# A change to a kernel

A Trainium2 kernel in raw Bass for eight cores. Each change is traced through the code before it is run; then its result is given, and at the end why.

## The inputs

From the reference program:

~~~python
D_MODEL = 1024
BATCH = 8
SEQ = 2048
DEPTH = 2
DEC_BATCH = 128
DEC_SEQ = 8
PAST_LEN = 16384
N_EVEN = (DEPTH + 1) // 2
N_ODD = DEPTH // 2
W_A = D_MODEL // 2
W_B = D_MODEL // 2
W_C = D_MODEL
CONV_A_WIDTH = 3
CONV_B_WIDTH = 31
POOL_WINDOWS = (2, 4, 8, 16)
N_POOL_GROUPS = len(POOL_WINDOWS)
POOL_GROUP = W_C // N_POOL_GROUPS
POOL_BUF = max(POOL_WINDOWS) - 1
PLE_DIM = 256
EVEN_SPLITS = (W_A, W_A, W_A, W_A, W_B, W_B, W_B)
IN_EVEN = sum(EVEN_SPLITS)
IN_ODD = 2 * W_C
EPS = 1e-6
def setup_inputs(seed: int = 0) -> dict:
    key = jax.random.key(seed)
    ks = jax.random.split(key, 24)
    f = jnp.float32
    n = lambda k, s, sc=1.0: (jax.random.normal(k, s, f) * sc).astype(f)
    return {
        "x_prompt": n(ks[0], (BATCH, SEQ, D_MODEL)),
        "x_sample": n(ks[1], (DEC_BATCH, DEC_SEQ, D_MODEL)),
        "state_conv_a": n(ks[2], (N_EVEN, DEC_BATCH, CONV_A_WIDTH - 1, W_A)),
        "state_conv_b": n(ks[3], (N_EVEN, DEC_BATCH, CONV_B_WIDTH - 1, W_B)),
        "state_pool": n(ks[4], (N_ODD, DEC_BATCH, POOL_BUF, W_C)),
        "p_prompt": n(ks[5], (DEPTH, BATCH, SEQ, PLE_DIM)),
        "p_sample": n(ks[6], (DEPTH, DEC_BATCH, DEC_SEQ, PLE_DIM)),
        "norm_g": 1.0 + n(ks[7], (DEPTH, D_MODEL), 0.02),
        "w_in_even": n(ks[8], (N_EVEN, D_MODEL, IN_EVEN), D_MODEL ** -0.5),
        "conv_a_w": n(ks[9], (N_EVEN, CONV_A_WIDTH, W_A), CONV_A_WIDTH ** -0.5),
        "conv_b_w": n(ks[10], (N_EVEN, CONV_B_WIDTH, W_B), CONV_B_WIDTH ** -0.5),
        "conv_b_bias": n(ks[11], (N_EVEN, W_B), 0.02),
        "ln_b_gamma": 1.0 + n(ks[12], (N_EVEN, W_B), 0.02),
        "ln_b_beta": n(ks[13], (N_EVEN, W_B), 0.02),
        "w_out_even": n(ks[14], (N_EVEN, W_A + W_B, D_MODEL), (W_A + W_B) ** -0.5),
        "w_in_odd": n(ks[15], (N_ODD, D_MODEL, IN_ODD), D_MODEL ** -0.5),
        "pool_map": n(ks[16], (N_ODD, N_POOL_GROUPS, POOL_GROUP, POOL_GROUP), POOL_GROUP ** -0.5),
        "pool_scale": 1.0 + n(ks[17], (N_ODD, W_C), 0.1),
        "w_out_odd": n(ks[18], (N_ODD, W_C, D_MODEL), W_C ** -0.5),
        "ple_proj": n(ks[19], (DEPTH, PLE_DIM, D_MODEL), PLE_DIM ** -0.5),
        "ple_gate": n(ks[20], (DEPTH, D_MODEL, D_MODEL), D_MODEL ** -0.5),
        "final_norm_g": 1.0 + n(ks[21], (D_MODEL,), 0.02),
    }
~~~

## The kernel

This version passes the check below. Parts that the changes do not touch are left out, as marked.

~~~python
import contextlib
import numpy as np
import concourse.bass as bass
import concourse.mybir as mybir
from concourse.bass_utils import run_bass_kernel_spmd
F32, BF16 = mybir.dt.float32, mybir.dt.bfloat16
ALU = mybir.AluOpType
AF = mybir.ActivationFunctionType
EPS = 1e-6
NCORES = 8
NSLOT = 4
GW = 612
PIECES = [("Fa0", 8), ("Fz0", 8), ("Fa1", 8), ("Fa2", 8), ("Fz1", 8), ("Fa3", 8)]
PIECES += [(f"A{half}{j}", 8) for j in range(4) for half in "ab"]
PIECES += [(f"O0{o}", 8) for o in range(4)] + [(f"G0{o}", 10) for o in range(4)]
PIECES += [(f"{n}{h * 2 + o}", k) for h in range(2) for n, k in (("U", 8), ("Z", 10)) for o in range(2)]
PIECES += [(f"O1{o}", 8) for o in range(4)] + [(f"G1{o}", 10) for o in range(4)]
CHUNKS = dict(PIECES)
OFFS = dict(zip([n for n, _ in PIECES], np.cumsum([0] + [128 * 256 * k for _, k in PIECES]).tolist()))
WTOTAL = sum(128 * 256 * k for _, k in PIECES)
class Unit:
    def __init__(self, kind, ti, npt):
        self.kind, self.ti = kind, ti
        self.S = kind == "S"
        self.T = 128 if self.S else 512
        self.first = not self.S and ti == 0
        self.last = self.S or ti == npt - 1
        self.odd = not self.S and ti % 2 == 1
        self.phase = 1 if self.S else ti // 2
    def v(self, ap):
        return ap.rearrange("p (s t) -> p s t", t=8) if self.S else ap
    def tap(self, ext, c, H, k):
        if not self.S:
            return ext[:, c, k:k + 512]
        L = H + 8
        return ext[:, c, 0:16 * L].rearrange("p (s l) -> p s l", l=L)[:, :, k:k + 8]
    def new(self, ext, c, H):
        return self.tap(ext, c, H, H)
def groups_of(it, un):
    st = it[0]
    if un.S:
        return {"N": 1, "F": 1, "C": 1, "A": 1, "ST": 1, "O": 1, "G": 2, "U": 1, "Z": 1, "M": 1}.get(st, 0)
    return {"N": 1, "F": 3, "C": 1, "A": 4, "ST": 2, "O": 1, "G": 2, "U4": 4, "U": 1, "Z": 1, "M": 1}.get(st, 0)
def master_plan(NPT):
    S = NPT
    P = [("P0", 0, 0)]
    def norm(u, i):
        return [("NR", u, (i, c)) for c in range(8)]
    def ys(u, *js):
        return [("Y", u, j) for j in js]
    def A(u, j):
        return [("A", u, j), ("AD", u, j)]
    def seq(text, **unit):
        out = []
        for word in text.split():
            st, u, j = word[:-2], unit[word[-2]], int(word[-1])
            out += A(u, j) if st == "A" else [(st, u, j)]
        return out
    def weave(*lists):
        out = []
        for n, it in enumerate(lists[0]):
            out.append(it)
            for other in lists[1:]:
                out += other[n:n + 1]
        for other in lists[1:]:
            out += other[len(lists[0]):]
        return out
    for t in range(NPT // 2):
# ... lines 69 to 74 left out
            P += q("Fa0 XCa0") + [("W4", 0, 0)] + [("X", b, n) for n in range(4)] + q("Fa1 XCa1") + [("N", b, 0)] + norm(b, 0)
            P += q("Fb0 Ca0 XCb0 Fb1 Ca1 XCb1 Fa2 Cb0 XCa2 Fb2 Cb1 XCb2 Fa3 Ca2 XCa3 Fb3 Cb2 XCb3 Aa0 Ca3 Ab0 Cb3")
            P += [("ST", a, 0), ("ST", b, 0)] + q("Aa1") + ys(a, 0) + q("Ab1") + ys(a, 1) + q("Aa2") + ys(a, 2) + q("Ab2") + ys(a, 3)
            P += q("Aa3") + ys(b, 0, 1) + q("Ab3") + ys(b, 2, 3)
        else:
            q = lambda text: seq(text, a=a, b=b, S=S)
            na, nb = norm(a - 2, 2), norm(a - 1, 2)
            P += na[:4] + q("Fa0 XCa0") + [("YS", a - 2, 0), ("N", a - 1, 2)] + na[4:] + q("FS0 XCS0") + [("YS", a - 2, 1)]
            P += q("Fa1") + nb[:4] + q("FS1 Ca0") + [("YS", a - 1, 0)] + q("XCa1 Fa2") + nb[4:] + q("CS0 XCS1 FS2 Ca1 XCa2") + [("YS", a - 1, 1)]
            P += q("Fa3 CS1 XCS2 FS3 Ca2 XCa3 CS2 XCS3 Aa0") + [("XL", b, 0)] + q("Ca3 AS0 CS3") + [("ST", a, 0), ("ST", S, 0)]
            P += q("Aa1") + ys(a, 0, 1) + q("AS1") + [("X", b, n) for n in range(4)] + [("N", b, 0)] + norm(b, 0) + ys(S, 0, 1)
            P += q("Fb0 XCb0 Fb1 XCb1 Aa2") + ys(a, 2, 3) + q("AS2 Cb0") + ys(S, 2, 3) + q("Ab2 Cb1 Fb2 XCb2 Fb3 XCb3 Ab0 Cb2 Ab1 Cb3")
            P += [("ST", b, 0)] + q("Aa3") + ys(b, 0) + q("AS3") + ys(b, 1) + q("Ab3") + ys(b, 2, 3)
        def block(st, l):
            one = lambda u: [(st, u, (l, c)) for c in range(2 if u == S else 8)]
            return one(a) + (one(S) if s else []), one(b)
        oa, ob = block("O", 0)
        ga, gb = block("G", 0)
        P += oa + ob + ([("SB", S, 0)] if more else []) + ga
        P += gb[:2] + [("N", a, 1)] + ([("N", S, 1)] if s else []) + weave(gb[2:], norm(a, 1), norm(S, 1) if s else [])
        P += [("UH", a, 0), ("U4", a, 0), ("N", b, 1)] + norm(b, 1) + [("Z", a, c) for c in range(4)]
        P += [("UH", b, 0), ("PL", a, 0), ("PL", a, 1)]
        if s:
            P += [("U", S, 0), ("Z", S, 0)]
        P += [("U4", b, 0)] + [("M", a, c) for c in range(4)]
        P += [("PL", S, 0)] if s else []
        P += [("Z", b, c) for c in range(4)] + [("UH", b, 1), ("PL", b, 0), ("PL", b, 1)]
        P += [("M", S, 0)] if s else []
        P += [("UH", a, 1)] + [("U", a, c) for c in range(4, 8)]
        P += [("M", b, c) for c in range(4)]
        P += [("U", S, 1)] if s else []
        P += [("UH", b, 2), ("PL", a, 2), ("PL", a, 3)]
        P += [("U", b, c) for c in range(4, 8)] + [("Z", a, c) for c in range(4, 8)]
        P += [("Z", S, 1), ("PL", S, 1)] if s else []
        P += [("UH", b, 3), ("PL", b, 2), ("PL", b, 3)]
        P += [("M", a, c) for c in range(4, 8)]
        P += [("M", S, 1)] if s else []
        oa, ob = block("O", 1)
        ga, gb = block("G", 1)
        P += [("Z", b, c) for c in range(4, 8)] + oa[:4] + [("M", b, c) for c in range(4, 8)] + oa[4:]
        if more:
            x = [("X", a + 2, n) for n in range(4)]
            P += ob[:4] + x[:2] + ob[4:] + x[2:] + [("X", S, n) for n in range(2)] + [("N", a + 2, 0), ("N", S, 0)] + ga
            P += weave(gb[:4], norm(a + 2, 0)) + [("N", a, 2)] + gb[4:] + norm(S, 0)
        else:
            P += ob + ga + gb[:2] + [("N", a, 2), ("N", S, 2)] + weave(gb[2:], norm(a, 2), norm(S, 2)) + [("N", b, 2)] + norm(b, 2)
    return P
def act_events(it, un):
    st, u, i = it
    if st == "X":
        return [("sqx", (u, i))]
    if st == "N":
        return [("ln", (u, i)), ("rr", (u, i))]
    if st == "F":
        return [("th", (u, i)), ("szb", (u, i))] + ([("nb", u)] if un.last and i == 3 else [])
    if st == "C":
        return [("xb", (u, i)), ("sqb", (u, i))]
    if st == "ST":
        return [("mean", u), ("lln", u), ("rs", u)]
    if st == "Y":
        return [("sy", (u, i))]
    if st == "A":
        return [("cgs", (u, i)), ("sza", (u, i)), ("a0", (u, i))]
    if st == "O":
        return [("hbO", (u, *i))]
    if st == "G":
        l, c = i
        top = 1 if un.S else 7
        return [("gth", (u, l, c))] + ([("sqG", (u, l, c - 1))] if c else []) + ([("sqG", (u, l, top))] if c == top else [])
    if st == "U4":
        return [("ue", (u, c)) for c in range(4)]
    if st == "U":
        return [("ue", (u, i))] + ([("npn", i)] if un.S else [])
    if st == "Z":
        return [("zs", (u, i))]
    return []
def dve_events(it, un):
    st, u, i = it
# ... lines 153 to 172 left out
    if st == "O":
        return [("hO", (u, *i))]
    if st == "G":
        return [("gt", (u, *i)), ("hG", (u, *i))]
    if st == "PL":
        out = []
        for p in (range(i * 2, i * 2 + 2) if un.S else (i,)):
            out += [("pl", (u, p, k)) for k in range(4 - p)] + ([("yh", (u, p))] if un.S else []) + [("yp", (u, p))]
            out += [("fx", (u, p, 0)), ("fx", (u, p, 1))] if un.first else []
        return out
    if st == "M":
        return [("ym", (u, c)) for c in (range(i * 4, i * 4 + 4) if un.S else (i,))]
    if st == "UH":
        return [("uh", (u, i))]
    return []
def build(NPT):
    S = NPT
    nc = bass.Bass("TRN2", target_bir_lowering=False)
    def din(name, shape):
        return nc.dram_tensor(name, list(shape), F32, kind="ExternalInput").ap()
    def dout(name, shape):
        return nc.dram_tensor(name, list(shape), F32, kind="ExternalOutput").ap()
    xp = din("xp", [NPT, 128, 8, 512]); xs = din("xs", [128, 8, 128])
# ... lines 196 to 198 left out
    PA = din("PA", [128, 4, 37]); PB = din("PB", [128, 8, 4]); w4 = din("w4", [128, 16, 8])
# ... lines 200 to 206 left out
    def sb(name, shape, dt=F32):
        return es.enter_context(nc.sbuf_tensor(name, list(shape), dt))
    ring = [sb(f"ring{i}", [128, 10 * 256], BF16) for i in range(NSLOT)]
    big = [sb(f"big{i}", [128, 8, 528]) for i in range(3)]
    hbf2 = [sb(f"hbf{i}", [128, 8, 512], BF16) for i in range(2)]
    ycat2 = [sb(f"ycat{i}", [128, 8, 512], BF16) for i in range(2)]
    pT2 = [sb(f"pT{i}", [128, 2, 512], BF16) for i in range(2)]
    glu2 = [sb(f"glu{i}", [128, 4, GW], BF16) for i in range(2)]
    szb2 = sb("szb2", [128, 8, 512], BF16)
# ... lines 216 to 222 left out
    rr2 = [sb(f"rr{i}", [128, 512]) for i in range(2)]
    dts = sb("dts", [128, 4, 528])
    dt_ = [dts[:, i, :] for i in range(4)]
    dt2 = [dts[:, 0:2, :], dts[:, 2:4, :]]
    et = [sb(f"et{i}", [128, 512]) for i in range(2)]
    qt = [sb(f"qt{i}", [128, 512]) for i in range(4)]
    xnt = [sb(f"xnt{i}", [128, 512]) for i in range(2)]
    sdt = sb("sdt", [128, 512])
    cst_sb = sb("cst_sb", [128, 96])
    pa = sb("pa", [128, 4, 37]); pb = sb("pb", [128, 8, 4])
    onesb = sb("onesb", [128, 128], BF16); c512 = sb("c512", [128, 128], BF16)
    hTs = sb("hTs", [128, 8, 128])
    hbfs = sb("hbfs", [128, 8, 128], BF16)
# ... lines 236 to 243 left out
    banks = [es.enter_context(nc.psum_tensor(f"bank{i}", [128, 512], F32)) for i in range(8)]
# ... lines 245 to 253 left out
    def bufs_of(u):
        b = Bufs()
        if u == S:
            b.hT, b.hbf, b.ycat, b.pT, b.szb = hTs, hbfs, ycats, pTs, szbs
            b.glu, b.cxe, b.ue, b.gl32, b.lnm, b.rr = glus, cxes, ues, gl32s[:], lnms, rrs
            b.sqx = ycats
        else:
            p, t = u % 2, u // 2
            b.hT = big[1] if p else big[2 * (t % 2)]
            b.hbf, b.ycat, b.pT, b.szb = hbf2[p], ycat2[p], pT2[p], szb2[:, 4 * p:4 * p + 4, :]
            b.glu, b.cxe, b.gl32, b.lnm, b.rr = glu2[p], cxe2[p], gl32, lnm2[p], rr2[p]
            b.ue = big[2 - 2 * (t % 2)][:, 4 * p:4 * p + 4, :]
            b.sqx = szb2 if u == 2 else b.hbf if u == 3 else b.ycat
        b.xb = b.ue
        b.lnr = b.rr
        b.xbb = b.ycat[:, 4:8, :]
        b.sq = b.ycat
        if u == 0:
            b.sqc = ues.bitcast(BF16)[:].rearrange("p a b -> p (a b)")[:, 0:2048].rearrange("p (j t) -> p j t", t=512)
        elif u == 2:
            b.sqc = ycat2[1][:, 4:8, :]
        else:
            b.sqc = glus if u == S else glu2[0]
        return b
    units = [Unit("P", t, NPT) for t in range(NPT)] + [Unit("S", NPT, NPT)]
    B = [bufs_of(u) for u in range(NPT + 1)]
    plan = master_plan(NPT)
# ... lines 281 to 286 left out
    pscv = lambda c: pb[:, c, 2:3]
    gv = lambda c, i: pb[:, c, (0, 1, 3)[i]:(0, 1, 3)[i] + 1]
    def pieces_of(it):
        st, u, i = it
        t = units[u].phase
        if st == "F":
            t = (t, 1 if t and units[u].odd else 0)
            return [(t, f"Fa{i}"), (t, f"Fz{i // 2}")]
        if st == "A":
            t = (t, 1 if t and units[u].odd and i < 2 else 0)
            return [(t, f"Aa{i}"), (t, f"Ab{i}")]
        if st == "U4":
            return [(t, "U0"), (t, "U1")]
        two = lambda name, c: [(t, f"{name}{2 * c}"), (t, f"{name}{2 * c + 1}")] if u == S else [(t, f"{name}{c // 2}")]
        if st in ("U", "Z"):
            return two(st, i)
        if st == "M":
            return two("Z", i)
        if st in ("O", "G"):
            return two(f"{st}{i[0]}", i[1])
        return []
    first_group = {}
    ng = 0
    for it in plan:
        first_group[it] = ng
        ng += groups_of(it, units[it[1]])
    table = {}
    def count(kind, key, by=1):
        table.setdefault(kind, {})
        table[kind][key] = by * (len(table[kind]) + 1)
# ... lines 317 to 323 left out
    def at(kind, *key):
        return table[kind][key if len(key) > 1 else key[0]]
    def last_group(it):
        return first_group[it] + groups_of(it, units[it[1]]) - 1
    load_no, loads, first_use, wlast = {}, [], [], []
# ... lines 329 to 336 left out
    NL = len(loads)
    def loads_of(it):
        return [load_no[key] for key in pieces_of(it)]
# ... lines 340 to 342 left out
        st, u, i = it
# ... lines 344 to 356 left out
    sp_plan, pool_plan, act_plan = [], [], []
    issued = 0
    for it in plan:
        st, u, i = it
# ... lines 361 to 375 left out
            elif u + 2 < S:
                pool_plan.append(("p", u + 2, 0))
        if st == "XC":
            sp_plan.append(("x4", u, i))
        if it == ("O", 0, (1, 0)):
            sp_plan += [("x", 2, 0), ("x", 2, 1)]
        if st == "XL":
            act_plan += [("x", u, 0), ("x", u, 1)]
        if st == "YS":
            act_plan.append(("y", u, i))
        if st == "NR" and i[0] == 2:
            if u == S:
                sp_plan += [("y", S, 0)] if i[1] == 7 else []
            elif u == 2 and i[1] in (3, 7):
                sp_plan.append(("y", u, i[1] // 4))
            elif u == 3 and i[1] % 2:
                sp_plan.append(("y", u, i[1] // 2))
        if it == ("F", S, 3):
            sp_plan.append(("nb_new",))
        if it == ("AD", S, 3):
            sp_plan.append(("na_s",))
        if it in (("Y", S, 3), ("PL", S, 0)):
            sp_plan.append(("stp", 0 if st == "Y" else 1))
        if it == ("U", S, 1):
# ... lines 400 to 404 left out
    def dma_kind(d):
        if d[0] == "w":
            return f"ring{d[1] % NSLOT}", 1
        if d[0] in ("x", "y"):
            return (f"{d[0]}{d[1] % 2}{d[2]}" if d[1] != S else f"{d[0]}S"), 1
        if d[0] == "p":
            return "pS" if d[1] == S else f"p{d[1] % 2}", 1
        if d[0] == "x4":
            return f"x4_{c_no[(d[1], d[2])] % 2}", 4
        if d[0] == "old":
            return "old", 2
        return d[0], 1
# ... lines 417 to 424 left out
    sm = {kind: es.enter_context(nc.semaphore(f"s_{kind}")) for kind in table}
    class Waits:
        def __init__(self, e):
            self.e, self.seen = e, {}
        def wait_ge(self, kind, *key):
            v = at(kind, *key)
            if self.seen.get(kind, 0) < v:
                self.seen[kind] = v
                self.e.wait_ge(sm[kind], v)
        def landed(self, *d):
            kind = dma_sem[d]
            v = table[kind][d]
            if self.seen.get(kind, 0) < v:
                self.seen[kind] = v
                self.e.wait_ge(sm[kind], v)
    def conv_row(u):
        return GW if u == S else 544
    def cxi(un, j):
        return j if un.S else 0
    def slot_view(n):
        return ring[n % NSLOT][:, 0:256 * CHUNKS[loads[n][1]]].rearrange("p (k n) -> p k n", n=256)
    bank_free = {}
    for it in plan:
        st, u, i = it
        un = units[u]
# ... lines 450 to 483 left out
    def bank(g):
        return banks[g % 8]
    def pe_program(pe):
        w = Waits(pe)
        def fresh(g):
            if g >= 8:
                kind, key = bank_free[g - 8]
                w.wait_ge(kind, *(key if isinstance(key, tuple) else (key,)))
            return bank(g)
        for it in plan:
            st, u, i = it
            un, b = units[u], B[u]
            T = un.T
# ... lines 497 to 626 left out
            elif st == "M":
                bk = fresh(g)
                for c in (range(i * 4, i * 4 + 4) if un.S else (i,)):
# ... lines 630 to 632 left out
                    for k2 in range(2):
                        if un.first:
                            w.wait_ge("fx", u, grp, 1)
                        else:
                            if un.S:
                                w.wait_ge("yh", u, grp)
                            w.wait_ge("yp", u, grp)
                        ins = pe.matmul(out, lhsT=wt[:, 8 + k2, hh * 128:(hh + 1) * 128], rhs=b.ycat[:, 2 * grp + k2, 0:T],
                                        start=(k2 == 0), stop=(k2 == 1))
                ins.then_inc(sm["mm"], 1)
    def act_program(act):
        w = Waits(act)
        now = None
        prev_rr = prev_rs = None
        def tables(name):
            nonlocal now
            if now != name:
                now = name
                act.preload_act_table_set(name)
        def et_free(it):
            n = et_no[it]
            if n >= 2:
                kind, key = et_reader[n - 2]
                w.wait_ge(kind, *key)
            return et[n % 2]
        def h_copy(u, l, c):
            b, un = B[u], units[u]
            w.wait_ge("hO", u, l, c)
            lo, hi = (c * 4, c * 4 + 4) if un.S else (c, c + 1)
            act.activation(out=b.hbf[:, lo:hi, 0:un.T], in_=b.hT[:, lo:hi, 0:un.T], func=AF.Copy).then_inc(sm["hbO"], 1)
        def square_gate(u, l, c):
            b, un = B[u], units[u]
            w.wait_ge("hG", u, l, c)
            lo, hi = (c * 4, c * 4 + 4) if un.S else (c, c + 1)
            act.activation(out=b.sq[:, lo:hi, 0:un.T], in_=b.hT[:, lo:hi, 0:un.T], func=AF.Square).then_inc(sm["sqG"], 1)
        tables("natural_log_exp_and_others")
        for it in plan:
            st, u, i = it
            un, b = units[u], B[u]
            T = un.T
            g = first_group[it]
            if st == "X":
                per = 4 if un.S else 2
                w.landed("x", u, 0 if un.S else i // 2)
                if u == 3:
                    w.wait_ge("mm", last_group(("G", 1, (1, 7))))
                act.activation(out=b.sqx[:, per * i:per * i + per, 0:T], in_=b.hT[:, per * i:per * i + per, 0:T], func=AF.Square).then_inc(sm["sqx"], 1)
            elif st == "N":
                tables("natural_log_exp_and_others")
                w.wait_ge("mm", g)
                if prev_rr:
                    w.wait_ge("rr", *prev_rr)
                act.activation(out=sdt[:, 0:T], in_=bank(g)[:, 0:T], func=AF.Ln, bias=EPS, scale=1.0 / 1024.0).then_inc(sm["ln"], 1)
                w.wait_ge("ln", u, i)
                rr = b.lnm if i == 2 else b.rr
# ... lines 688 to 691 left out
                elif u in (2, 3):
                    w.wait_ge("nrm", u - 2, 1, 7)
                act.activation(out=rr[:, 0:T], in_=sdt[:, 0:T], func=AF.Exp, scale=-0.5).then_inc(sm["rr"], 1)
                prev_rr = (u, i)
            elif st == "F":
# ... lines 697 to 699 left out
                e = et_free(it)
                act.activation(out=e[:, 0:T], in_=bank(g if un.S else g + 1)[:, o:o + T], func=AF.Tanh, scale=0.5).then_inc(sm["th"], 1)
                w.wait_ge("mm", last_group(it))
                o = 256 if un.S else 0
                act.activation(out=b.szb[:, i, 0:T], in_=bank(last_group(it))[:, o:o + T], func=AF.Silu).then_inc(sm["szb"], 1)
                if un.last and i == 3:
                    w.wait_ge("gl32", u, 3)
                    act.activation(out=b.gl32, in_=b.gl32, func=AF.Copy, scale=0.5).then_inc(sm["nb"], 1)
            elif st == "C":
                w.wait_ge("mm", g)
                if u == 2:
                    w.landed("y", 0, 0)
                    w.landed("y", 0, 1)
                act.activation(out=b.xb[:, i, 0:T], in_=bank(g)[:, 0:T], func=AF.Identity, bias=biasv(i)).then_inc(sm["xb"], 1)
                if u in (1, 3, S):
                    w.landed("x4", u if un.S else u - 1, i)
                act.activation(out=b.sqc[:, i, 0:T], in_=bank(g)[:, 0:T], func=AF.Square, bias=biasv(i)).then_inc(sm["sqb"], 1)
            elif st == "ST":
                tables("natural_log_exp_and_others")
                w.wait_ge("mm", last_group(it))
                if u in (2, 3):
                    w.wait_ge("nrm", u - 2, 2, 7)
                act.activation(out=b.lnm[:, 0:T], in_=bank(g)[:, 0:T], func=AF.Copy).then_inc(sm["mean"], 1)
                w.wait_ge("var", u)
                w.wait_ge("rr", *prev_rr)
                if prev_rs is not None:
                    w.wait_ge("rs", prev_rs)
                act.activation(out=sdt[:, 0:T], in_=b.lnr[:, 0:T], func=AF.Ln).then_inc(sm["lln"], 1)
                w.wait_ge("lln", u)
                act.activation(out=b.lnr[:, 0:T], in_=sdt[:, 0:T], func=AF.Exp, scale=-0.5).then_inc(sm["rs"], 1)
                prev_rs = u
            elif st == "Y":
                tables("silu_and_others")
                w.wait_ge("xn", u, i)
                e = et_free(it)
                act.activation(out=e[:, 0:T], in_=xnt[y_no[it] % 2][:, 0:T], func=AF.Silu, bias=betv(i), scale=gamv(i)).then_inc(sm["sy"], 1)
            elif st == "A":
                tables("silu_and_others")
# ... lines 738 to 741 left out
                q = qt[n % 2]
                act.activation(out=q[:, 0:T], in_=bank(g)[:, 0:T], func=AF.Copy).then_inc(sm["cgs"], 1)
                w.wait_ge("mm", last_group(it))
                o = 384 if un.S else 0
                act.activation(out=qt[2 + n % 2][:, 0:T], in_=bank(last_group(it))[:, o:o + T], func=AF.Silu).then_inc(sm["sza"], 1)
                w.wait_ge("cx", u, i)
                act.activation(out=un.v(q[:, 0:T]), in_=un.tap(b.cxe, cxi(un, i), 2, 0), func=AF.Identity, scale=cawv(i, 0)).then_inc(sm["a0"], 1)
            elif st == "O":
                h_copy(u, *i)
            elif st == "G":
# ... lines 752 to 754 left out
                e = et_free(it)
                act.activation(out=e[:], in_=bank(g)[:], func=AF.Tanh, scale=0.5).then_inc(sm["gth"], 1)
                top = 1 if un.S else 7
                if oc:
                    square_gate(u, l, oc - 1)
                if oc == top:
                    square_gate(u, l, top)
            elif st == "U4":
                for c in range(4):
                    w.wait_ge("mm", g + c)
                    act.activation(out=un.new(b.ue, c, 15), in_=bank(g + c)[:, 0:T], func=AF.Copy).then_inc(sm["ue"], 1)
            elif st == "U" and un.S:
                w.wait_ge("mm", g)
                w.landed("stp", i)
                dst = b.ue[:].rearrange("p c (s l) -> p c s l", l=23)[:, :, :, 15:23]
                act.activation(out=dst, in_=bank(g)[:].rearrange("p (c s t) -> p c s t", s=16, t=8), func=AF.Copy).then_inc(sm["ue"], 1)
                act.activation(out=npn[:, i * 4:i * 4 + 4, :].rearrange("p c t -> p (c t)"), in_=bank(g)[:], func=AF.Copy).then_inc(sm["npn"], 1)
            elif st == "U":
                w.wait_ge("mm", g)
                if un.first:
                    w.wait_ge("fx", u, (i - 4) // 2, 1)
                else:
                    w.wait_ge("yp", u, (i - 4) // 2)
                if un.odd:
                    w.wait_ge("uh", u, 1)
                else:
                    w.wait_ge("uh", u + 1, 0)
                act.activation(out=un.new(b.ue, i % 4, 15), in_=bank(g)[:, 0:T], func=AF.Copy).then_inc(sm["ue"], 1)
            elif st == "YS":
                issue(act, w, ("y", u, i))
            elif st == "XL":
                issue(act, w, ("x", u, 0))
                issue(act, w, ("x", u, 1))
            elif st == "Z":
                tables("silu_and_others")
                w.wait_ge("mm", g)
                n = z_no[(u, i)]
                if n >= 8:
                    w.wait_ge("ym", *z_key[n - 8])
                act.activation(out=zst[n % 8], in_=bank(g)[:], func=AF.Silu).then_inc(sm["zs"], 1)
    def dve_program(dve):
        w = Waits(dve)
        def y_b(u, j):
            T = units[u].T
            b = B[u]
            w.wait_ge("sy", u, j)
            w.wait_ge("szb", u, j)
            dve.tensor_tensor(out=b.ycat[:, 4 + j, 0:T], in0=et[et_no[("Y", u, j)] % 2][:, 0:T], in1=b.szb[:, j, 0:T], op=ALU.mult).then_inc(sm["yb"], 1)
        late = None
        def y_rest():
            nonlocal late
            if late is not None:
                y_b(*late)
            late = None
        def h_add(u, l, c, bk):
            b, un = B[u], units[u]
            lo, hi = (c * 4, c * 4 + 4) if un.S else (c, c + 1)
            h = b.hT[:, lo:hi, 0:un.T].rearrange("p c t -> p (c t)")
            dve.tensor_tensor(out=h, in0=bk[:], in1=h, op=ALU.add).then_inc(sm["hO"], 1)
        for it in plan:
            st, u, i = it
            un, b = units[u], B[u]
            T = un.T
            g = first_group[it]
            L = 16 * 23 if un.S else 15 + 512
# ... lines 820 to 837 left out
                                  in1=w4h[:].rearrange("p a m -> p (a m)").unsqueeze(2).broadcast_to([128, 128, 32]), op=ALU.mult).then_inc(sm["w4"], 1)
                w.landed("PA")
            elif st == "NR":
                n, c = i
                w.wait_ge("rr", u, n)
                if n == 0:
                    w.landed("x", u, 0)
                    if not un.S:
                        w.landed("x", u, 1)
                else:
                    w.wait_ge("hG", u, n - 1, 1 if un.S else 7)
                if n == 0 and u in (2, 3):
                    w.wait_ge("mm", last_group(("G", u - 2, (1, 7))))
                dst = (b.hT if n == 2 else b.hbf)[:, c, 0:T]
                rr = b.lnm if n == 2 else b.rr
                dve.scalar_tensor_tensor(out=dst, in0=b.hT[:, c, 0:T], scalar=gv(c, n), in1=rr[:, 0:T], op0=ALU.mult, op1=ALU.mult).then_inc(sm["nrm"], 1)
            elif st == "F":
                if not un.S and u:
                    if u >= 2:
                        w.landed("x4", u - 2, i)
                        w.wait_ge("mm", last_group(("ST", 1, 0)))
                    w.wait_ge("glu", u - 1, i)
                    dve.tensor_copy(out=b.glu[:, i, 0:30], in_=B[u - 1].glu[:, i, 512:542]).then_inc(sm["gh"], 1)
# ... lines 861 to 913 left out
                    dve.tensor_copy(out=ha2[u % 2][:, i:i + 1, :], in_=b.cxe[:, :, 512:514]).then_inc(sm["cs"], 1)
            elif st == "AD":
# ... lines 916 to 926 left out
                w.wait_ge("a2", u, i)
                w.wait_ge("mm", last_group(("A", u, i)) if un.S else ga + 2)
                dve.tensor_tensor(out=dt_[1][:, 0:T], in0=pg, in1=dt_[3][:, 0:T], op=ALU.mult).then_inc(sm["a3"], 1)
                w.wait_ge("a3", u, i)
                w.wait_ge("sza", u, i)
                dve.tensor_tensor(out=b.ycat[:, i, 0:T], in0=dt_[1][:, 0:T], in1=qt[2 + n % 2][:, 0:T], op=ALU.mult).then_inc(sm["ya"], 1)
                y_rest()
                if un.S and i == 3:
# ... lines 935 to 944 left out
                w.wait_ge("gt", u, l, oc)
                w.wait_ge("hbO", u, l, oc)
                lo, hi = (oc * 4, oc * 4 + 4) if un.S else (oc, oc + 1)
                h = b.hT[:, lo:hi, 0:T].rearrange("p c t -> p (c t)")
                dve.scalar_tensor_tensor(out=h, in0=d[:, 0:512], scalar=0.5, in1=h, op0=ALU.mult, op1=ALU.add).then_inc(sm["hG"], 1)
            elif st == "PL":
                for p in (range(i * 2, i * 2 + 2) if un.S else (i,)):
                    win = 16 >> p
                    c = (2 * p) % 4
                    w.wait_ge("ue", u, i if un.S else 2 * p + 1)
                    if not un.S:
                        w.wait_ge("uh", u, (2 if un.odd else 1) if p >= 2 else 0)
                    ue = b.ue[:, c:c + 2, :]
                    cur, lo = ue, 0
                    for lvl in range(4 - p):
                        sh = 1 << lvl
# ... lines 961 to 968 left out
                    if un.S:
# ... lines 970 to 972 left out
                        dve.scalar_tensor_tensor(out=un.v(dst[:, 1, :]), in0=seqs(cur, 1), scalar=1.0 / float(win), in1=seqs(ue, 1),
                                                 op0=ALU.mult, op1=ALU.subtract).then_inc(sm["yp"], 1)
                        w.wait_ge("yh", u, p)
                    else:
                        dve.scalar_tensor_tensor(out=dst, in0=cur[:, :, 15:527], scalar=1.0 / float(win), in1=ue[:, :, 15:527],
                                                 op0=ALU.mult, op1=ALU.subtract).then_inc(sm["yp"], 1)
                    w.wait_ge("yp", u, p)
                    if un.first:
                        f1 = dt2[p % 2][:, :, 0:16]
                        cnt = cnt_t[:, (3 - p) * 16:(4 - p) * 16].unsqueeze(1).broadcast_to([128, 2, 16])
                        dve.tensor_tensor(out=f1, in0=cur[:, :, 15:31], in1=cnt, op=ALU.mult).then_inc(sm["fx"], 1)
                        w.wait_ge("fx", u, p, 0)
                        dve.tensor_tensor(out=b.ycat[:, 2 * p:2 * p + 2, 0:16], in0=f1, in1=ue[:, :, 15:31], op=ALU.subtract).then_inc(sm["fx"], 1)
                        w.wait_ge("fx", u, p, 1)
            elif st == "M":
                w.wait_ge("mm", g if un.S else first_group[("M", u, i | 1)])
                w.wait_ge("zs", u, i)
                z = zst[z_no[(u, i)] % 8]
                for c in (range(i * 4, i * 4 + 4) if un.S else (i,)):
                    o = (c % 4) * 128 if un.S else 0
                    dve.scalar_tensor_tensor(out=b.ycat[:, c, 0:T], in0=bank(g)[:, o:o + T], scalar=pscv(c), in1=z[:, o:o + T], op0=ALU.mult, op1=ALU.mult).then_inc(sm["ym"], 1)
            elif st == "UH":
                h = (i // 2 if un.odd else i) * 4
                if not un.odd:
                    if u and i == 0:
                        w.wait_ge("uh", u - 1, 3)
                    dve.tensor_copy(out=b.ue[:, :, 0:15], in_=hu[:, h:h + 4, :]).then_inc(sm["uh"], 1)
                elif i % 2 == 0:
                    w.wait_ge("ue", u - 1, h + 3)
                    dve.tensor_copy(out=b.ue[:, :, 0:15], in_=B[u - 1].ue[:, :, 512:527]).then_inc(sm["uh"], 1)
                else:
                    w.wait_ge("ue", u, h + 3)
                    dve.tensor_copy(out=hu[:, h:h + 4, :], in_=b.ue[:, :, 512:527]).then_inc(sm["uh"], 1)
    def issue(e, w, d):
        sem = sm[dma_sem[d]]
        if d[0] == "cst":
            e.dma_start(out=cst_sb[:], in_=cst).then_inc(sem, 16)
        elif d[0] == "PA":
            e.dma_start(out=pa[:], in_=PA).then_inc(sem, 16)
        elif d[0] == "PB":
            e.dma_start(out=pb[:], in_=PB).then_inc(sem, 16)
        elif d[0] == "w4":
            e.dma_start(out=w4h[:], in_=w4).then_inc(sem, 16)
        elif d[0] == "sta":
            e.dma_start(out=cxes[:], in_=sta).then_inc(sem, 16)
        elif d[0] == "stb":
            w.wait_ge("mm", last_group(("ST", 0, 0)))
            e.dma_start(out=stage, in_=stb).then_inc(sem, 16)
        elif d[0] == "stp":
            if d[1] == 0:
                w.wait_ge("xc", S, 3)
            else:
                w.wait_ge("yp", S, 1)
            e.dma_start(out=ues[:], in_=stp[:, d[1] * 4:d[1] * 4 + 4, :]).then_inc(sem, 16)
        elif d[0] == "w":
            n = d[1]
            name = loads[n][1]
            size = 256 * CHUNKS[name]
            if n >= NSLOT:
                w.wait_ge("mm", wlast[n - NSLOT])
            if n in (0, 1):
                w.landed("x", 0, n)
            src = wts[OFFS[name]:OFFS[name] + 128 * size].rearrange("(p n) -> p n", p=128)
            e.dma_start(out=ring[n % NSLOT][:, 0:size], in_=src).then_inc(sem, 16)
        elif d[0] == "x":
            u, h = d[1], d[2]
            if u == S:
                e.dma_start(out=hTs[:], in_=xs).then_inc(sem, 16)
            else:
                if u == 2:
                    w.wait_ge("yp", 1, 3)
                    w.wait_ge("uh", 1, 3)
                elif u == 3:
                    w.landed("y", 1, h)
                elif u == 1:
                    w.landed("w", 0)
                e.dma_start(out=B[u].hT[:, h * 4:h * 4 + 4, 0:512], in_=xp[u][:, h * 4:h * 4 + 4, :]).then_inc(sem, 16)
        elif d[0] == "y":
            u, h = d[1], d[2]
            if u == S:
                w.wait_ge("nrm", S, 2, 7)
                e.dma_start(out=y_s, in_=hTs[:]).then_inc(sem, 16)
            else:
                n = 2 if u == 3 else 4
                w.wait_ge("nrm", u, 2, h * n + n - 1)
                e.dma_start(out=y_p[u][:, h * n:h * n + n, :], in_=B[u].hT[:, h * n:h * n + n, 0:512]).then_inc(sem, 16)
        elif d[0] == "p":
            u, l = d[1], d[2]
            if u == S:
                e.dma_start(out=pTs[:], in_=psm).then_inc(sem, 16)
            else:
                if l:
                    w.wait_ge("mm", last_group(("G", u, (0, 7))))
                elif u >= 2:
                    w.wait_ge("mm", last_group(("G", u - 2, (1, 7))))
                e.dma_start(out=pT2[u % 2][:], in_=pp[u][:, 2 * l:2 * l + 2, :]).then_inc(sem, 16)
        elif d[0] == "x4":
            u, j = d[1], d[2]
            n = c_no[(u, j)]
            if n >= 2:
                w.wait_ge("mm", first_group[c_item[n - 2]])
            w.wait_ge("setup", 4)
            if u == S:
# ... lines 1076 to 1079 left out
            for tap in range(4):
                e.dma_start(out=dst[32 * tap:32 * tap + 32, :, 0:width - 4], in_=B[u].glu[:, j, tap:tap + width - 4]).then_inc(sem, 16)
        elif d[0] == "na_s":
            w.wait_ge("nas", 0)
            e.dma_start(out=na_s, in_=nas).then_inc(sem, 16)
        elif d[0] == "nb_new":
            w.wait_ge("nb", S)
            e.dma_start(out=nb_new, in_=gl32s[:]).then_inc(sem, 16)
        elif d[0] == "np_new":
            w.wait_ge("npn", 1)
            e.dma_start(out=np_new, in_=npn).then_inc(sem, 16)
        elif d[0] == "na_p":
            w.wait_ge("cs", NPT - 1, 3)
            e.dma_start(out=na_p, in_=ha2[1][:]).then_inc(sem, 16)
        elif d[0] == "nb_p":
# ... lines 1095 to 1102 left out
    def pool_program(pool):
        w = Waits(pool)
        for d in pool_plan:
            issue(pool, w, d)
    def sp_program(sp):
        w = Waits(sp)
        for d in sp_plan:
            issue(sp, w, d)
        for kind in table:
            if kind.endswith(("_sp", "_pool", "_act")):
                sp.wait_ge(sm[kind], max(table[kind].values()))
    block = es.enter_context(nc.Block())
    @block.tensor
    def _(e):
        pe_program(e)
    @block.scalar
    def _(e):
        act_program(e)
    @block.vector
    def _(e):
        dve_program(e)
    @block.gpsimd
    def _(e):
        pool_program(e)
    @block.sync
    def _(e):
        sp_program(e)
    es.close()
    return nc
def make_consts():
    c = np.zeros((128, 96), np.float32)
    for g, w in enumerate((2, 4, 8, 16)):
        c[:, g * 16:(g + 1) * 16] = (1.0 / np.minimum(np.arange(16) + 1, w)).astype(np.float32)[None, :]
    c[np.arange(128), 64 + np.arange(128) % 32] = 1.0
    return c
def chunked(a):
    return a.reshape(-1, 128, a.shape[-1]).transpose(1, 0, 2)
SHUFFLE = np.arange(128).reshape(4, 32).T.reshape(-1)
UNSHUFFLE = np.argsort(SHUFFLE)
GROUPS = [6, 7, 4, 5, 2, 3, 0, 1]
# ... lines 1143 to 1160 left out
def core_inputs(i, NPT, wts, x_prompt, x_sample, state_conv_a, state_conv_b, state_pool, p_prompt, p_sample,
# ... lines 1162 to 1165 left out
    PA = np.concatenate([conv_a_w[0], conv_b_w[0], conv_b_bias, ln_b_gamma, ln_b_beta], axis=0)
    PB = np.concatenate([norm_g, pool_scale.reshape(1, 4, 256)[:, ::-1].reshape(1, 1024), final_norm_g[None, :]], axis=0)
# ... lines 1168 to 1170 left out
    def ext(st, new, width):
        s, r, ft = st.shape
        out = np.zeros((128, ft // 128, width), np.float32)
        e = np.zeros((128, ft // 128, s, r + new), np.float32)
        e[:, :, :, 0:r] = st.reshape(s, r, ft // 128, 128).transpose(3, 2, 0, 1)
        out[:, :, 0:s * (r + new)] = e.reshape(128, ft // 128, s * (r + new))
        return out
# ... lines 1178 to 1188 left out
_NC_CACHE = {}
def kernel(**inputs):
    inputs = {k: np.asarray(v) for k, v in inputs.items()}
    NPT = inputs["x_prompt"].shape[1] // 512
# ... lines 1193 to 1198 left out
    R = res.results
    def rows(a, per):
        c = a.shape[1]
        return a.reshape(128, c, -1, per).transpose(2, 3, 1, 0).reshape(-1, per, c * 128)
# ... lines 1203 to 1213 left out
~~~

## The check

Each version is built for the chip and then run in the instruction-level simulator with its race detector on. The run must end, and the outputs must be finite and agree with the reference within bounds. A version can fail by a data race, a semaphore race, a deadlock, NaN or inf, wrong values, a read of memory that it has not written, or a refusal by the build. The simulator fills memory that was never written with NaN and refuses most reads of bytes that still belong to an earlier tile. The race detector takes semaphore waits and drains, with what follows from them, as order. Queue order serves between TensorE's matmuls and transposes, except in the row-tile case below; on another engine it does not order a compute instruction's write after an earlier compute instruction's read, whatever the distance. It also counts as data races, when nothing orders them, two engines on one PSUM bank and 32-partition quadrant, reads included; two matmuls from different row tiles of one tiling mode into one bank and quadrant; and two Pool instructions in which different Q7 cores both read or both write the same 16 partitions, the cores being counted from each operand's start partition. A wait on an engine's compute instruction covers its earlier compute instructions. Most reads of SBUF or PSUM bytes last written under another tensor's name are refused, padding included.

## Change 1, to the kernel above

~~~diff
--- before.py
+++ after.py
@@ -78,46 +78,43 @@
             P += q("Aa3") + ys(b, 0, 1) + q("Ab3") + ys(b, 2, 3)
         else:
             q = lambda text: seq(text, a=a, b=b, S=S)
-            na, nb = norm(a - 2, 2), norm(a - 1, 2)
-            P += na[:4] + q("Fa0 XCa0") + [("YS", a - 2, 0), ("N", a - 1, 2)] + na[4:] + q("FS0 XCS0") + [("YS", a - 2, 1)]
-            P += q("Fa1") + nb[:4] + q("FS1 Ca0") + [("YS", a - 1, 0)] + q("XCa1 Fa2") + nb[4:] + q("CS0 XCS1 FS2 Ca1 XCa2") + [("YS", a - 1, 1)]
-            P += q("Fa3 CS1 XCS2 FS3 Ca2 XCa3 CS2 XCS3 Aa0") + [("XL", b, 0)] + q("Ca3 AS0 CS3") + [("ST", a, 0), ("ST", S, 0)]
-            P += q("Aa1") + ys(a, 0, 1) + q("AS1") + [("X", b, n) for n in range(4)] + [("N", b, 0)] + norm(b, 0) + ys(S, 0, 1)
-            P += q("Fb0 XCb0 Fb1 XCb1 Aa2") + ys(a, 2, 3) + q("AS2 Cb0") + ys(S, 2, 3) + q("Ab2 Cb1 Fb2 XCb2 Fb3 XCb3 Ab0 Cb2 Ab1 Cb3")
-            P += [("ST", b, 0)] + q("Aa3") + ys(b, 0) + q("AS3") + ys(b, 1) + q("Ab3") + ys(b, 2, 3)
+            nb = norm(a - 1, 2)
+            P += q("Fa0") + [("X", b, 0), ("X", b, 1)] + norm(S, 0) + [("N", a - 1, 2)] + q("XCa0 FS0 XCS0") + [("X", b, 2), ("X", b, 3)]
+            P += nb[:4] + q("Fa1") + [("N", b, 0), ("YS", a - 1, 0)] + norm(b, 0) + q("FS1") + nb[4:] + [("YS", a - 1, 1)]
+            P += q("Fb0 Ca0 XCa1 CS0 XCS1 Fb1 Ca1 XCb0 CS1 XCb1 Fa2 Cb0 XCa2 FS2 Cb1 XCS2 Fb2 Ca2 XCb2 Fa3 CS2 XCa3 FS3 Cb2 XCS3 Fb3")
+            P += q("Ca3 XCb3 Aa0 CS3 AS0 Cb3") + [("ST", a, 0), ("ST", S, 0), ("ST", b, 0)] + q("Ab0") + ys(a, 0) + q("Aa1") + ys(a, 1) + q("AS1")
+            P += q("Ab1") + ys(a, 2) + q("Aa2") + ys(a, 3) + q("AS2") + ys(S, 0, 1) + q("Ab2") + ys(b, 0) + q("Aa3") + ys(b, 1) + q("AS3")
+            P += ys(S, 2, 3) + q("Ab3") + ys(b, 2, 3)
         def block(st, l):
             one = lambda u: [(st, u, (l, c)) for c in range(2 if u == S else 8)]
             return one(a) + (one(S) if s else []), one(b)
         oa, ob = block("O", 0)
         ga, gb = block("G", 0)
         P += oa + ob + ([("SB", S, 0)] if more else []) + ga
-        P += gb[:2] + [("N", a, 1)] + ([("N", S, 1)] if s else []) + weave(gb[2:], norm(a, 1), norm(S, 1) if s else [])
-        P += [("UH", a, 0), ("U4", a, 0), ("N", b, 1)] + norm(b, 1) + [("Z", a, c) for c in range(4)]
-        P += [("UH", b, 0), ("PL", a, 0), ("PL", a, 1)]
-        if s:
-            P += [("U", S, 0), ("Z", S, 0)]
-        P += [("U4", b, 0)] + [("M", a, c) for c in range(4)]
+        n = 1 if s else 2
+        P += gb[:n] + [("N", a, 1)] + ([("N", S, 1)] if s else []) + weave(gb[n:], norm(a, 1), norm(S, 1) if s else [])
+        m = lambda u, *cs: [("M", u, c) for c in cs]
+        P += [("UH", a, 0), ("U4", a, 0), ("N", b, 1)] + [("Z", a, c) for c in range(4)] + [("PL", a, 1)] + norm(b, 1)
+        P += [("U", S, 0), ("Z", S, 0)] if s else []
+        P += [("UH", b, 0), ("U4", b, 0), ("PL", a, 0)] + ([("PL", S, 1)] if s else [])
+        P += [("Z", b, c) for c in range(4)] + [("UH", b, 1), ("PL", b, 1), ("PL", b, 0)] + m(a, 2, 3, 0, 1)
         P += [("PL", S, 0)] if s else []
-        P += [("Z", b, c) for c in range(4)] + [("UH", b, 1), ("PL", b, 0), ("PL", b, 1)]
-        P += [("M", S, 0)] if s else []
-        P += [("UH", a, 1)] + [("U", a, c) for c in range(4, 8)]
-        P += [("M", b, c) for c in range(4)]
-        P += [("U", S, 1)] if s else []
-        P += [("UH", b, 2), ("PL", a, 2), ("PL", a, 3)]
-        P += [("U", b, c) for c in range(4, 8)] + [("Z", a, c) for c in range(4, 8)]
-        P += [("Z", S, 1), ("PL", S, 1)] if s else []
-        P += [("UH", b, 3), ("PL", b, 2), ("PL", b, 3)]
-        P += [("M", a, c) for c in range(4, 8)]
-        P += [("M", S, 1)] if s else []
+        P += [("UH", a, 1)] + [("U", a, c) for c in range(4, 8)] + m(b, 2, 3, 0, 1)
+        P += [("UH", b, 2)] + [("U", b, c) for c in range(4, 8)] + [("PL", a, 2), ("PL", a, 3)]
+        P += m(S, 0) if s else []
+        P += [("Z", a, c) for c in range(4, 8)]
+        P += [("U", S, 1), ("Z", S, 1)] if s else []
+        P += [("UH", b, 3), ("PL", b, 2), ("PL", b, 3)] + ([("PL", S, 2), ("PL", S, 3)] if s else [])
+        P += [("Z", b, c) for c in range(4, 8)] + m(a, 4, 5, 6, 7) + m(b, 4, 5, 6, 7) + (m(S, 1) if s else [])
         oa, ob = block("O", 1)
         ga, gb = block("G", 1)
-        P += [("Z", b, c) for c in range(4, 8)] + oa[:4] + [("M", b, c) for c in range(4, 8)] + oa[4:]
+        P += oa
         if more:
             x = [("X", a + 2, n) for n in range(4)]
             P += ob[:4] + x[:2] + ob[4:] + x[2:] + [("X", S, n) for n in range(2)] + [("N", a + 2, 0), ("N", S, 0)] + ga
-            P += weave(gb[:4], norm(a + 2, 0)) + [("N", a, 2)] + gb[4:] + norm(S, 0)
+            P += gb[:2] + [("N", a, 2)] + weave(gb[2:], norm(a, 2)) + norm(a + 2, 0)
         else:
-            P += ob + ga + gb[:2] + [("N", a, 2), ("N", S, 2)] + weave(gb[2:], norm(a, 2), norm(S, 2)) + [("N", b, 2)] + norm(b, 2)
+            P += ob + ga + gb[:1] + [("N", a, 2), ("N", S, 2)] + weave(gb[1:], norm(a, 2)) + norm(S, 2) + [("N", b, 2)] + norm(b, 2)
     return P
 def act_events(it, un):
     st, u, i = it
@@ -176,7 +173,7 @@
         return [("gt", (u, *i)), ("hG", (u, *i))]
     if st == "PL":
         out = []
-        for p in (range(i * 2, i * 2 + 2) if un.S else (i,)):
+        for p in (i,):
             out += [("pl", (u, p, k)) for k in range(4 - p)] + ([("yh", (u, p))] if un.S else []) + [("yp", (u, p))]
             out += [("fx", (u, p, 0)), ("fx", (u, p, 1))] if un.first else []
         return out
@@ -259,11 +256,11 @@
             b.sqx = ycats
         else:
             p, t = u % 2, u // 2
-            b.hT = big[1] if p else big[2 * (t % 2)]
+            b.hT = big[(0, 1, 2, 0)[u]]
             b.hbf, b.ycat, b.pT, b.szb = hbf2[p], ycat2[p], pT2[p], szb2[:, 4 * p:4 * p + 4, :]
             b.glu, b.cxe, b.gl32, b.lnm, b.rr = glu2[p], cxe2[p], gl32, lnm2[p], rr2[p]
-            b.ue = big[2 - 2 * (t % 2)][:, 4 * p:4 * p + 4, :]
-            b.sqx = szb2 if u == 2 else b.hbf if u == 3 else b.ycat
+            b.ue = big[2 - t % 2][:, 4 * p:4 * p + 4, :]
+            b.sqx = szb2 if u == 2 else ycat2[0] if u == 3 else b.ycat
         b.xb = b.ue
         b.lnr = b.rr
         b.xbb = b.ycat[:, 4:8, :]
@@ -290,10 +287,8 @@
         st, u, i = it
         t = units[u].phase
         if st == "F":
-            t = (t, 1 if t and units[u].odd else 0)
             return [(t, f"Fa{i}"), (t, f"Fz{i // 2}")]
         if st == "A":
-            t = (t, 1 if t and units[u].odd and i < 2 else 0)
             return [(t, f"Aa{i}"), (t, f"Ab{i}")]
         if st == "U4":
             return [(t, "U0"), (t, "U1")]
@@ -379,8 +374,6 @@
             sp_plan.append(("x4", u, i))
         if it == ("O", 0, (1, 0)):
             sp_plan += [("x", 2, 0), ("x", 2, 1)]
-        if st == "XL":
-            act_plan += [("x", u, 0), ("x", u, 1)]
         if st == "YS":
             act_plan.append(("y", u, i))
         if st == "NR" and i[0] == 2:
@@ -388,8 +381,10 @@
                 sp_plan += [("y", S, 0)] if i[1] == 7 else []
             elif u == 2 and i[1] in (3, 7):
                 sp_plan.append(("y", u, i[1] // 4))
-            elif u == 3 and i[1] % 2:
+            elif u in (0, 3) and i[1] % 2:
                 sp_plan.append(("y", u, i[1] // 2))
+                if u == 0 and i[1] > 1:
+                    sp_plan += [("x", 3, h) for h in ((2, 3) if i[1] == 7 else (i[1] // 2 - 1,))]
         if it == ("F", S, 3):
             sp_plan.append(("nb_new",))
         if it == ("AD", S, 3):
@@ -673,9 +668,9 @@
             g = first_group[it]
             if st == "X":
                 per = 4 if un.S else 2
-                w.landed("x", u, 0 if un.S else i // 2)
+                w.landed("x", u, 0 if un.S else i if u == 3 else i // 2)
                 if u == 3:
-                    w.wait_ge("mm", last_group(("G", 1, (1, 7))))
+                    w.wait_ge("mm", first_group[("N", 0, 2)])
                 act.activation(out=b.sqx[:, per * i:per * i + per, 0:T], in_=b.hT[:, per * i:per * i + per, 0:T], func=AF.Square).then_inc(sm["sqx"], 1)
             elif st == "N":
                 tables("natural_log_exp_and_others")
@@ -707,9 +702,8 @@
                     act.activation(out=b.gl32, in_=b.gl32, func=AF.Copy, scale=0.5).then_inc(sm["nb"], 1)
             elif st == "C":
                 w.wait_ge("mm", g)
-                if u == 2:
-                    w.landed("y", 0, 0)
-                    w.landed("y", 0, 1)
+                if u in (2, 3):
+                    w.landed("y", 1, u - 2)
                 act.activation(out=b.xb[:, i, 0:T], in_=bank(g)[:, 0:T], func=AF.Identity, bias=biasv(i)).then_inc(sm["xb"], 1)
                 if u in (1, 3, S):
                     w.landed("x4", u if un.S else u - 1, i)
@@ -758,6 +752,8 @@
                 if oc:
                     square_gate(u, l, oc - 1)
                 if oc == top:
+                    if un.odd and un.last and l:
+                        tables("natural_log_exp_and_others")
                     square_gate(u, l, top)
             elif st == "U4":
                 for c in range(4):
@@ -782,9 +778,6 @@
                 act.activation(out=un.new(b.ue, i % 4, 15), in_=bank(g)[:, 0:T], func=AF.Copy).then_inc(sm["ue"], 1)
             elif st == "YS":
                 issue(act, w, ("y", u, i))
-            elif st == "XL":
-                issue(act, w, ("x", u, 0))
-                issue(act, w, ("x", u, 1))
             elif st == "Z":
                 tables("silu_and_others")
                 w.wait_ge("mm", g)
@@ -841,9 +834,8 @@
                 n, c = i
                 w.wait_ge("rr", u, n)
                 if n == 0:
-                    w.landed("x", u, 0)
-                    if not un.S:
-                        w.landed("x", u, 1)
+                    for h in range(1 if un.S else 4 if u == 3 else 2):
+                        w.landed("x", u, h)
                 else:
                     w.wait_ge("hG", u, n - 1, 1 if un.S else 7)
                 if n == 0 and u in (2, 3):
@@ -948,10 +940,10 @@
                 h = b.hT[:, lo:hi, 0:T].rearrange("p c t -> p (c t)")
                 dve.scalar_tensor_tensor(out=h, in0=d[:, 0:512], scalar=0.5, in1=h, op0=ALU.mult, op1=ALU.add).then_inc(sm["hG"], 1)
             elif st == "PL":
-                for p in (range(i * 2, i * 2 + 2) if un.S else (i,)):
+                for p in (i,):
                     win = 16 >> p
                     c = (2 * p) % 4
-                    w.wait_ge("ue", u, i if un.S else 2 * p + 1)
+                    w.wait_ge("ue", u, p // 2 if un.S else 2 * p + 1)
                     if not un.S:
                         w.wait_ge("uh", u, (2 if un.odd else 1) if p >= 2 else 0)
                     ue = b.ue[:, c:c + 2, :]
@@ -1022,6 +1014,7 @@
             if d[1] == 0:
                 w.wait_ge("xc", S, 3)
             else:
+                w.wait_ge("yp", S, 0)
                 w.wait_ge("yp", S, 1)
             e.dma_start(out=ues[:], in_=stp[:, d[1] * 4:d[1] * 4 + 4, :]).then_inc(sem, 16)
         elif d[0] == "w":
@@ -1032,6 +1025,8 @@
                 w.wait_ge("mm", wlast[n - NSLOT])
             if n in (0, 1):
                 w.landed("x", 0, n)
+            if n == 3:
+                w.landed("x", 1, 1)
             src = wts[OFFS[name]:OFFS[name] + 128 * size].rearrange("(p n) -> p n", p=128)
             e.dma_start(out=ring[n % NSLOT][:, 0:size], in_=src).then_inc(sem, 16)
         elif d[0] == "x":
@@ -1043,17 +1038,18 @@
                     w.wait_ge("yp", 1, 3)
                     w.wait_ge("uh", 1, 3)
                 elif u == 3:
-                    w.landed("y", 1, h)
+                    w.landed("y", 0, h)
                 elif u == 1:
                     w.landed("w", 0)
-                e.dma_start(out=B[u].hT[:, h * 4:h * 4 + 4, 0:512], in_=xp[u][:, h * 4:h * 4 + 4, :]).then_inc(sem, 16)
+                n = 2 if u == 3 else 4
+                e.dma_start(out=B[u].hT[:, h * n:h * n + n, 0:512], in_=xp[u][:, h * n:h * n + n, :]).then_inc(sem, 16)
         elif d[0] == "y":
             u, h = d[1], d[2]
             if u == S:
                 w.wait_ge("nrm", S, 2, 7)
                 e.dma_start(out=y_s, in_=hTs[:]).then_inc(sem, 16)
             else:
-                n = 2 if u == 3 else 4
+                n = 2 if u in (0, 3) else 4
                 w.wait_ge("nrm", u, 2, h * n + n - 1)
                 e.dma_start(out=y_p[u][:, h * n:h * n + n, :], in_=B[u].hT[:, h * n:h * n + n, 0:512]).then_inc(sem, 16)
         elif d[0] == "p":
~~~

### Trace

1. The diff, hunk by hunk.
- `master_plan`, second pass (a=2, b=3, S=4): unit 3's F and C items are woven with those of 2 and S, and `ST a, ST S, ST b` follow all the C items. Middle section: PL in order 1, 0; M in order 2, 3, 0, 1; the S pools are split. End: the norms move.
- `dve_events` and the DVE's PL: for S, the index is now the pool p itself.
- `bufs_of`: hT of unit 3 becomes big[0]; ue of units 2 and 3 becomes big[1]; sqx of unit 3 becomes ycat2[0].
- `pieces_of`: the second weight loads for odd units go.
- `sp_plan`/`act_plan`: y of unit 0 in four parts, x of unit 3 in four parts on SP, XL removed.
- ACT: X waits, C waits on y(1, u-2), a table preload. DVE: NR waits on four x parts. `issue`: stp, w 3, x and y.

2. Is big[0] free when x(3,h) lands? x(3,h) fills chunks 2h and 2h+1 after `w.landed("y", 0, h)`, and y(0,h) reads those same two chunks after `nrm` (0,2,2h+1). First trip: c=1 queues y 0; c=3 queues y 1 and x 0. Last: c=7 queues y 3, x 2 and x 3. Every part is covered.

3. Is big[1] free when ACT writes xb of units 2 and 3? Unit 2 takes chunks 0-3 after y(1,0), unit 3 takes chunks 4-7 after y(1,1). `w.landed("y", 1, u - 2)` matches the halves.

4. sqx of unit 3 overwrites ycat2[0], last read as unit 0's squares by N(0,2). `w.wait_ge("mm", first_group[("N", 0, 2)])` closes that. N(3,0) then reads it on PE before Ca0, so later writers behind Ca0's `mm` are ordered after it.

5. Does the four-slot weight ring still turn? Second pass loads: Fa0, Fz0, Fa1, Fa2, Fz1, Fa3. Fz1 takes the slot of Fa0, whose last use Fb0 precedes item Fa2. Fa3 takes the slot of Fz0, last used by Fb1, earlier than item Fa3. Pieces Aa0 and Ab0 follow Fb1 and Fb2. Later, Z2 and Z3 replace Z0 and Z1, and M(S,0) stands just before Z(a,4). No load waits on a later use.

6. Can Z deadlock on zst? Taking Z numbers in plan order (the numbering is left out), second pass: Z a0-3 are 16-19, Z S0 is 20, Z b0-3 are 21-24. Number 24 waits for ym(2,0), which stands later in the plan. DVE reaches M(2,0) needing PE's M(2,1). Its bank is eight groups back, the fourth group of U4 b, already emptied by ACT. So DVE proceeds and ACT is released. Number 33, Z(3,7), waits for ym(2,4); M(2,4) and M(2,5) reuse the banks of Z a6 and a7, emptied earlier. No cycle there.

7. Do the reordered pools lose an order? U(i=4,5) waits on yp or fx of p=0, which reads ue chunks 0 and 1; U(i=6,7) waits on p=1. Each PL trip waits on `yp` before it ends, so UH's rewrite of columns 0:15 follows the reads. For S, `stp` 1 waits for both yp(S,0) and yp(S,1), and `p // 2` picks the right ue event. Nothing opens.

8. XC and C order: both run a0, S0, a1, S1, b0, b1, a2, S2, b2, a3, S3, b3, and every XC n stands after C n-2, so `c_item[n - 2]` is never ahead of its wait. The F halo copy for unit 3 waits on `glu` of unit 2, behind unit 2's own read of glu2[1].

9. w 3 now waits for x(1,1), and x(1) waits for w 0. The queue order of those issues is left out, so no verdict rests on it.

10. Which statistics buffers now overlap in time? `b.sqc = ycat2[1][:, 4:8, :]` for u=2 is unchanged. `b.xbb = b.ycat[:, 4:8, :]` for u=3 is the same ycat2[1][:, 4:8]. In the old plan `("ST", a, 0)` came before Cb0, so sqc of unit 2 was consumed before unit 3's conv output. In the new plan Cb0 follows Ca1, and ST a comes after Cb3.

11. Is sqc really read at ST, not at C? ST owns two groups for a prompt unit. In F, units from 2 on wait for `last_group(("ST", 1, 0))` before reusing glu, where sqc of unit 1 is glu2[0]. That supports a read at ST.

12. Who writes xbb, and when? The lines are left out. ACT's C writes only xb (fp32, in ue) and sqc, while c512 is bf16, so a bf16 copy on DVE has to exist before ST's matmuls; the per-chunk place is C. On that reading, DVE writes ycat2[1][:, 4+i] after xb(3,i).

13. By hand for i=0: ACT writes xb(2,0)² into chunk 4 at Ca0; DVE writes unit 3's bf16 value over it at Cb0; ST(2) then sums that as a square. This is ordered and wrong. For i=3: the plan ends Ca3, XCb3, Aa0, CS3, AS0, Cb3, ST a. PE's C(3,3) lets ACT produce xb(3,3), which lets DVE write chunk 7, while PE goes straight on to ST(2) and reads chunk 7.

14. Does a bank wait separate them? ST(2)'s groups reuse the banks eight back: Cb3, AS0, CS3, the four of Aa0, then Ca3. The waits are for Ca3's and Aa0's readers, all ahead of C(3,3) on ACT and DVE. Nothing printed orders PE's read of chunk 7 and DVE's write. The Trainium skill's overview says the engines run in parallel and synchronise only through semaphores.

15. Would a copy made inside DVE's ST item escape? It would follow ST(2)'s statistics there. The left-out lines could hold that, which keeps some chance of a pass.

16. Weighing: the big[0]/big[1] swap, the ring, the zst reuse and the pool order all close. The remaining fault is ycat2[1][:, 4:8], shared by unit 2's squares and unit 3's bf16 copy with ST(2) moved behind Cb3. Chunks 4-6 would give wrong statistics, but chunk 7's unordered PE read against the DVE write is met during the run, before outputs are compared. The forecast is a data race.

Verdict before the run: it fails with a data race (chance of passing: 27 in 100).

### Result

The version failed with a data race.

~~~text
RaceCondition: Single-core race (core 0)
WRITE(ycat1) without proper synchronization with prior op READ(ycat1) which is PE instruction #2400, but this WRITE is only synchronized with PE instructions through #2392.
Prior Instruction I-2945 :  PE Matmult out=[dt.float32@bank3_set:[[512, 128], [1, 512]]] in=[dt.bfloat16@ycat1_set+3584:[[4096, 128], [1, 512]], dt.bfloat16@c512_set:[[128, 128], [1, 128]]] start_tensor_calc=False stop_tensor_calc=True tile_size=(128, 128) tile_position=(0, 0)  update:S[s_mm]++1
Current Instruction I-7017 : DVE TensorCopy out=[dt.bfloat16@ycat1_set+3584:[[4096, 128], [1, 512]]] in=[dt.float32@big1_set+3696:[[4224, 128], [1, 512]]]  update:S[s_xbb]++1
~~~

## Trying a fix

Steps 13 and 14 found this: PE #2400 is ST(2)'s read of chunk 7 (`ycat1`, 3584 = 7·512), and DVE's xbb copy, ordered only through #2392, overwrites it. Unit 2's squares need chunks unused until all three ST items end; ycat2[1] chunks 0-3 qualify.

~~~diff
--- before.py
+++ after.py
@@ -269,5 +269,5 @@
             b.sqc = ues.bitcast(BF16)[:].rearrange("p a b -> p (a b)")[:, 0:2048].rearrange("p (j t) -> p j t", t=512)
         elif u == 2:
-            b.sqc = ycat2[1][:, 4:8, :]
+            b.sqc = ycat2[1][:, 0:4, :]
         else:
             b.sqc = glus if u == S else glu2[0]
~~~

Unit 1's last squares in ycat2[1] are read by N(1,2), before Ca0, so ACT's wait on Ca0 covers them. Unit 3 first writes chunks 0-3 in AD(3,0), behind the `mm` of A(3,0), which follows ST(2). No count or allocation changes. The risk is a left-out user of chunks 0-3, or a later fault in the second pass's pools, banks or final norms that this race hid; a pass is likelier. Chance of passing: 79 in 100.

The patched version failed with a data race.

~~~text
RaceCondition: Single-core race (core 0)
READ(lnms) without proper synchronization with prior op WRITE(lnms) which is DVE instruction #482, but this READ is only synchronized with DVE instructions through #479.
Prior Instruction I-7225 : DVE TensorCopy out=[dt.float32@lnms_set:[[128, 128], [1, 128]]] in=[dt.float32@cxes_set+8:[[640, 128], [10, 64], [1, 2]]]  update:S[s_nas]++1
Current Instruction I-7227 : DVE TensorTensor out=[dt.float32@dts_set:[[2112, 128], [1, 128]]] in=[dt.float32@ues_set+736:[[1472, 128], [1, 128]], dt.float32@lnms_set:[[128, 128], [1, 128]]] op=AluOpType.subtract  update:S[s_xc]++1
  F
~~~

### A second try, on top of the first

The `ycat1` race of the first try is gone; another that it hid shows. DVE #482, `nas`, copies two columns per sequence of `cxes` into `lnms`, so `nas` is likely a view of `lnms`, filled under `if un.S and i == 3` of AD. The next instruction, of kind `xc`, subtracts `lnms` from `ues` at 736 = 2·368 (1472 / 4 = 368): it is Y(S,2), ordered only through #479. A wait would not do, since the mean itself is overwritten. The change's lines `... + ys(b, 1) + q("AS3")` and `P += ys(S, 2, 3) + q("Ab3") ...` set this off; the old plan had all of S's Y items before AS3. A repair can read the mean in Y(S,2) and Y(S,3) before AD(S,3). Exchanging them with Y(b,1) does that and keeps every run of Y items at two at most.

~~~diff
--- before.py
+++ after.py
@@ -84,6 +84,6 @@
             P += q("Fb0 Ca0 XCa1 CS0 XCS1 Fb1 Ca1 XCb0 CS1 XCb1 Fa2 Cb0 XCa2 FS2 Cb1 XCS2 Fb2 Ca2 XCb2 Fa3 CS2 XCa3 FS3 Cb2 XCS3 Fb3")
             P += q("Ca3 XCb3 Aa0 CS3 AS0 Cb3") + [("ST", a, 0), ("ST", S, 0), ("ST", b, 0)] + q("Ab0") + ys(a, 0) + q("Aa1") + ys(a, 1) + q("AS1")
-            P += q("Ab1") + ys(a, 2) + q("Aa2") + ys(a, 3) + q("AS2") + ys(S, 0, 1) + q("Ab2") + ys(b, 0) + q("Aa3") + ys(b, 1) + q("AS3")
-            P += ys(S, 2, 3) + q("Ab3") + ys(b, 2, 3)
+            P += q("Ab1") + ys(a, 2) + q("Aa2") + ys(a, 3) + q("AS2") + ys(S, 0, 1) + q("Ab2") + ys(b, 0) + q("Aa3") + ys(S, 2, 3) + q("AS3")
+            P += ys(b, 1) + q("Ab3") + ys(b, 2, 3)
         def block(st, l):
             one = lambda u: [(st, u, (l, c)) for c in range(2 if u == S else 8)]
~~~

Every reading of S's mean now precedes the `nas` write, and the waits of Y's own chain and of AD cover the reads. The counts follow the plan. The `et` slots close: Y(S,3) needs Y(b,0)'s `yb`, which AD(2,3) issues earlier through `y_rest`. SP again queues `stp` 0 before `na_s`. The second pass's pools, S halves and final norms have yet to be met by the detector, so another hidden fault is the main risk. Chance of passing: 69 in 100.

The patched version passed the check.

The pass confirms both moves together; it was not run on a chip. They cure the two faults and add no wait. The cost is that Y(3,1) now follows A(S,3) in the plan. Unit 2's squares need their chunks only until ST(2) has read them, not "until all three ST items end". "The next instruction" is not shown: the ids are I-7225 and I-7227. That Y's own waits cover its reads guesses at left-out lines.

## Why change 1 failed

A buffer that two units share holds one unit's values only until the other's next write, so the reduction must have read them by then, and where the two are on different engines, as here, a semaphore must say so. The message shows the pair without that order, and the Trainium skill's overview gives the rule: engines synchronise only through semaphores. Before the change ST(2) stood ahead of unit 3's first conv output. A chip would be harmed: chunk 7 is unordered, and chunks 4 to 6 already hold unit 3's values when ST(2) reads them (not run on a chip). The message shows only chunk 7; the claim for chunks 4 to 6 rests on a left-out wait of ST(2) for unit 2's last bf16 copy, which DVE makes after unit 3's first three.

The second fault lies on one engine. On one engine, a buffer reused within a unit must have its last reader ahead of the new write in the plan, and a same-engine read after a write needs a wait or an explicit drain as well. A wait alone would order the read and still hand it the new value.

The trace in hindsight. The forecast was right, for the right cause. Steps 10, 13 and 14 decided it, and they hold: the aliased chunks, ST a behind Cb3, and no bank wait between. Recounted: the eight groups before ST(2) are Cb3, AS0, CS3, four of Aa0 and Ca3; Z number 24 waits on number 16, ym(2,0), and number 33 on number 25, ym(2,4); the XC order, the four parts of big[0] and the halves of big[1] hold.

Step 12 inferred the DVE copy and its place at C from left-out lines; the message confirms the copy with `s_xbb` and a TensorCopy. That settles step 15's doubt: the copy needs PE only through #2392, so it is not behind ST(2). Step 16 spoke of one remaining fault, and the first try's run showed a second: no step compared the place of S's last Y items with A(S,3), whose tail is left out but for `if un.S and i == 3`. Step 9 stayed open on left-out issue order; the patched version keeps those lines and passes.

To carry over. When a plan reorder lets one stage run before another stage or another unit's reduction, list every buffer view that the two alias, within a unit as well as across units, and check that the last read stands ahead of the new write and is waited for before it.
